# A change to a kernel

A Trainium2 kernel in Tile. Each change is traced through the code before it is run; then its result is given, and at the end why.

## The inputs

From the reference program:

~~~python
D_MODEL = 1024
BATCH = 1
SEQ = 512
DEPTH = 1
HEAD_DIM = 64
N_HEADS_A = 8
N_HEADS_B = 8
WIDTH_A = N_HEADS_A * HEAD_DIM
WIDTH_B = N_HEADS_B * HEAD_DIM
ROPE_DIM = HEAD_DIM // 4
ROPE_THETA = 500000.0
IDX_HEADS = 8
IDX_DIM = 64
TOPK_MAX = 256
BLOCK_Q = 128
D_FF = 4 * D_MODEL
EPS = 1e-6
IN_SPLITS = (WIDTH_A, WIDTH_A, WIDTH_A,
             WIDTH_B, WIDTH_B, WIDTH_B,
             IDX_HEADS * IDX_DIM, IDX_DIM,
             IDX_HEADS,
             D_MODEL, D_MODEL)
IN_COLS = sum(IN_SPLITS)
kernel_name = "hybrid_dsa_stickbreaking_sqrelu_block"
_drawn_inputs = setup_inputs
def setup_inputs(seed: int = 0) -> dict:
    key = jax.random.key(seed)
    ks = jax.random.split(key, 16)
    f32 = jnp.float32
    nrm = lambda k, shape, fan_in: jax.random.normal(k, shape, f32) * (fan_in ** -0.5)
    gain = lambda k: 1.0 + 0.05 * jax.random.normal(k, (DEPTH, D_MODEL), f32)
    return {
        "x": jax.random.normal(ks[0], (BATCH, SEQ, D_MODEL), f32),
        "c": jax.random.normal(ks[1], (BATCH, D_MODEL), f32),
        "w_ada": nrm(ks[2], (DEPTH, D_MODEL, 6 * D_MODEL), D_MODEL),
        "b_ada": 0.01 * jax.random.normal(ks[3], (DEPTH, 6 * D_MODEL), f32),
        "g_pre_mix": gain(ks[4]),
        "w_in": nrm(ks[5], (DEPTH, D_MODEL, IN_COLS), D_MODEL),
        "w_up_a": nrm(ks[6], (DEPTH, WIDTH_A, D_MODEL), WIDTH_A),
        "w_up_b": nrm(ks[7], (DEPTH, WIDTH_B, D_MODEL), WIDTH_B),
        "w_out": nrm(ks[8], (DEPTH, D_MODEL, D_MODEL), D_MODEL),
        "g_post_mix": gain(ks[9]),
        "g_pre_ffn": gain(ks[10]),
        "w_ff1": nrm(ks[11], (DEPTH, D_MODEL, D_FF), D_MODEL),
        "w_ff2": nrm(ks[12], (DEPTH, D_FF, D_MODEL), D_FF),
        "g_post_ffn": gain(ks[13]),
    }
def setup_inputs(seed=0):
    import zlib
    import numpy as np
    out = dict(_drawn_inputs(seed))
    spreads = {}
    factors = {'b_ada': 2.92}
    for name, (base, spread) in spreads.items():
        noise = np.random.default_rng([zlib.crc32(name.encode()), seed]).standard_normal(out[name].shape)
        drawn = base * np.exp(spread * noise) if base else spread * noise
        out[name] = __import__('jax').numpy.asarray(drawn.astype(out[name].dtype))
    for name, factor in factors.items():
        out[name] = (out[name] * factor).astype(out[name].dtype)
    return out
~~~

## The kernel

This version passes the check below. Parts that the changes do not touch are left out, as marked.

~~~python
from contextlib import ExitStack
import concourse.bass as bass
import concourse.tile as tile
from concourse import mybir
from concourse.masks import make_identity
F32 = mybir.dt.float32
F32R = mybir.dt.float32r
BF16 = mybir.dt.bfloat16
AF = mybir.ActivationFunctionType
ALU = mybir.AluOpType
AX = mybir.AxisListType
P = 128
D = 1024
L = 512
NT = L // P
KT = D // P
HD = 64
NH = 8
FF = 4096
MF = FF // P
TOPK = 128
EPS = 1e-6
VA1 = 512 - HD - NH
VREST = (512 - VA1 + 512) // 2
V_CUTS = ((0, 3), (3, 6), (6, 8))
IDX_SCALE = (HD ** -0.5) * (NH ** -0.5)
QK_SCALE = HD ** -0.5
FILL = -3.0e38
SENT = -3.4e38
OFF = -1.0e30
ISC0 = (0, 0, 256, 640)
# ... lines 32 to 38 stand in the diff
    nc = tc.nc
    es = ExitStack()
    with es:
        per = es.enter_context(tc.tile_pool(name="per", bufs=1))
        psum = es.enter_context(tc.tile_pool(name="psum", bufs=2, space=bass.MemoryType.PSUM))
        cnt = [0]
        def uid(name):
            cnt[0] += 1
# ... lines 47 to 54 stand in the diff
            ident0 = eye.tile([P, P], F32, name="ident0")
            make_identity(nc, ident0)
            nc.vector.tensor_copy(identr, ident0)
            nc.vector.tensor_copy(identb, ident0)
        ident = identr.bitcast(F32)
        strict = per.tile([P, P], BF16, name="strict")
        nc.gpsimd.memset(strict, 0.0)
        nc.gpsimd.affine_select(out=strict, in_=strict, pattern=[[-1, P]], compare_op=ALU.is_gt,
                                fill=OFF, base=0, channel_multiplier=1)
        zero = per.tile([P, 1], F32, name="zero")
        nc.gpsimd.memset(zero, 0.0)
        eps = per.tile([P, 1], F32, name="eps")
        nc.gpsimd.memset(eps, EPS)
        mod = per.tile([P, 48], F32, name="mod")
        g1 = per.tile([P, KT], F32, name="g1")
        g2 = per.tile([P, KT], F32, name="g2")
        ga = per.tile([P, 2 * KT], F32, name="ga")
        def stage(src, w=D):
            st = per.tile([P, D], F32, name=uid("st"), tag="st", bufs=3)
            nc.sync.dma_start(st[:, :w], src)
            return st
# ... lines 76 to 91 stand in the diff
            nc.vector.tensor_tensor(ga[:, i:i + 1], mod[:, j:j + 1], vec[:, g0:g0 + 1], op=ALU.mult)
        def bank(tag, dt=F32):
            return psum.tile([P, 512], dt, name=uid(tag), tag=tag, bufs=2)
        def mm(o, lhsT, rhs, start, stop):
            nc.tensor.matmul(o, lhsT, rhs, start=start, stop=stop)
        def mm3(o, s_hi, s_lo, m_hi, m_lo, first, last):
            mm(o, s_hi, m_hi, first, False)
            mm(o, s_hi, m_lo, False, False)
            mm(o, s_lo, m_hi, False, last)
        def small(w=1):
            return per.tile([P, w], F32, name=uid("sm"), tag=f"small{w}", bufs=12 if w == 1 else 4)
        def rstd_of(parts):
            r = parts[0]
            if len(parts) == 2:
                r = small()
                nc.vector.tensor_tensor(r, parts[0], parts[1], op=ALU.add)
            nc.scalar.activation(r, r, AF.Sqrt, scale=1.0 / D, bias=eps)
            nc.vector.reciprocal(r, r)
            return r
        flip = [0]
        def evac(dst, src):
            flip[0] += 1
            if flip[0] % 3:
                nc.scalar.activation(dst, src, AF.Copy)
            else:
                nc.vector.tensor_copy(dst, src)
        h_es = ExitStack()
        hpool = h_es.enter_context(tc.tile_pool(name="hT", bufs=1))
        hTh = [hpool.tile([P, L], F32R, name=f"hTh{k}") for k in range(KT)]
# ... lines 121 to 171 stand in the diff
                mm3(acc_q[t], hTh[k][:, ts], hTl[k][:, ts], hi[:, :512], lo[:, :512], k == 0, k == KT - 1)
            for t in range(3):
                ts = slice(t * P, (t + 1) * P)
                mm3(acc_k[t], hTh[k][:, ts], hTl[k][:, ts], kh, kl, k == 0, k == KT - 1)
        isc = slot("isc", a=1)[:, 0]
        kw = isc[:, 1152:1152 + NT * (HD + NH)].rearrange("p (t d) -> p t d", t=NT)
        for t in range(NT):
            nc.scalar.activation(qi[:, t], acc_q[t], AF.Copy)
        va = slot("va")
        def first_out(t, ps):
            nc.vector.tensor_copy(kw[:, t, :HD], ps[:, :HD])
            nc.vector.tensor_scalar(kw[:, t, HD:], ps[:, HD:HD + NH], IDX_SCALE, None, op0=ALU.mult)
            nc.scalar.activation(va[:, t, :VA1], ps[:, HD + NH:], AF.Copy)
        for t in range(NT):
            ps = acc_k[t] if t < 3 else bank("o")
# ... lines 187 to 194 stand in the diff
            n = NT * nh * 8
            v1, v2 = v[:, :, :, 0:8], v[:, :, :, 8:16]
            ra, rb = row("ra"), row("rb")
            a, b, d, e = (r[:, i * 256:i * 256 + n].rearrange("p (t h d) -> p t h d", t=NT, h=nh)
                          for r in (ra, rb) for i in range(2))
            nc.vector.tensor_tensor(a, v1, co, op=ALU.mult)
            nc.vector.tensor_tensor(b, v2, si, op=ALU.mult)
            nc.vector.tensor_tensor(d, v2, co, op=ALU.mult)
# ... lines 203 to 232 stand in the diff
            ps = bank("s")
            mm(ps[:, :n], q[:, b * P:(b + 1) * P], kk[:, 0, :n], True, False)
            mm(ps[:, :n], q[:, b * P:(b + 1) * P], kk[:, 1, :n], False, not more)
            return ps
        mask = tp.tile([P, 1280], BF16, name="mask")
        nc.gpsimd.memset(mask[:, :P], 0.0)
        nc.gpsimd.affine_select(out=mask[:, :P], in_=mask[:, :P], pattern=[[-1, P]], compare_op=ALU.is_ge,
                                fill=OFF, base=0, channel_multiplier=1)
# ... lines 241 to 253 stand in the diff
                        r = row("rel")
                        nc.scalar.activation(r[:, :n], ps[:, :n], AF.Relu)
                        dst = isc[:, ISC0[b]:ISC0[b] + n]
                        w = kw[:, b, HD + h:HD + h + 1]
                        if h == 0:
                            nc.vector.tensor_scalar(dst, r[:, :n], w, None, op0=ALU.mult)
                        else:
                            nc.vector.scalar_tensor_tensor(dst, r[:, :n], w, dst, op0=ALU.mult, op1=ALU.add)
                    yield
            for b in range(1, NT):
                dg = isc[:, ISC0[b] + b * P:ISC0[b] + (b + 1) * P]
                nc.gpsimd.affine_select(out=dg, in_=dg, pattern=[[-1, P]], compare_op=ALU.is_ge,
                                        fill=FILL, base=0, channel_multiplier=1)
            for i in range(TOPK // 8):
                for b in range(1, NT):
                    cur = isc[:, ISC0[b]:ISC0[b] + (b + 1) * P]
                    m8 = small(8)
                    nc.vector.max(out=m8, in_=cur)
                    nc.vector.match_replace(out=cur, in_to_replace=m8, in_values=cur, imm_value=SENT)
                yield
            for b in range(1, NT):
                n = (b + 1) * P
                nc.vector.tensor_scalar(mask[:, MSK0[b]:MSK0[b] + n], isc[:, ISC0[b]:ISC0[b] + n],
                                        -3.3e38, OFF, op0=ALU.is_gt, op1=ALU.mult)
            yield
        def attend(hp, qk, v_src, rows):
            pT = [pt_tile(e) for e in range(2)]
            for b in range(NT):
                n = (b + 1) * P
                for e in range(2):
                    p = rows(qk[e][0], qk[e][1], b)
                    ps = bank("tr")
                    for j in range(b + 1):
                        nc.tensor.transpose(ps[:, j * P:(j + 1) * P], p[:, j * P:(j + 1) * P], ident)
                    src = ps[:, :n].rearrange("p (j q) -> p j q", q=P)
                    dst = pT[e][:, b * P:b * P + (b + 1) * PT_STRIDE].rearrange("p (j q) -> p j q", q=PT_STRIDE)[:, :, :P] \
                        if b * P + (b + 1) * PT_STRIDE <= PT_WORDS else None
                    if dst is None:
                        evac(pT[e][:, b * P:b * P + b * PT_STRIDE].rearrange("p (j q) -> p j q", q=PT_STRIDE)[:, :, :P], src[:, :b])
                        evac(pT[e][:, b * P + b * PT_STRIDE:b * P + b * PT_STRIDE + P], src[:, b])
                    else:
                        evac(dst, src)
                yield
            o = bank("o")
            for j in range(NT):
                for e in range(2):
                    h = 2 * hp + e
                    mm(o[e * HD:(e + 1) * HD, j * P:], v_src[:, j, h * HD:(h + 1) * HD],
                       pT[e][:, j * PT_STRIDE + j * P:j * PT_STRIDE + L], j == 0, j == NT - 1)
            return o
        def rows_a(q, kk, b):
            n = (b + 1) * P
            ps = scores(q, kk, b)
            nm, sm = small(), small()
            p = row("p")
            nc.vector.tensor_tensor_reduce(out=p[:, :n], in0=ps[:, :n], in1=mask[:, MSK0[b]:MSK0[b] + n], scale=-1.0,
                                           scalar=3.0e38, op0=ALU.add, op1=ALU.min, accum_out=nm)
            nc.scalar.activation(p[:, :n], p[:, :n], AF.Exp, scale=-1.0, bias=nm, accum_out=sm)
            nc.vector.reciprocal(sm, sm)
            nc.vector.tensor_scalar(p[:, :n], p[:, :n], sm, None, op0=ALU.mult)
            return p
        def rows_b(q, kk, b):
            n = (b + 1) * P
            ps = scores(q, kk, b, True)
            mm(ps[:, b * P:n], identb, strict, False, True)
            a, be = row("a"), row("be")
            nc.scalar.activation(a[:, :n], ps[:, :n], AF.Sigmoid, scale=-1.0)
            nc.scalar.activation(be[:, :n], ps[:, :n], AF.Sigmoid)
            nc.vector.tensor_tensor_scan(a[:, n - 1::-1], a[:, n - 1::-1], zero.to_broadcast([P, n]), 1.0,
                                         op0=ALU.mult, op1=ALU.add)
            nc.vector.tensor_tensor(be[:, :n - 1], be[:, :n - 1], a[:, 1:n], op=ALU.mult)
            return be
        tens = {}
        def cols_T(src):
            hi, lo = wload(src)
            ps = bank("mm")
            for k in range(KT):
                cs = slice(k * P, (k + 1) * P)
# ... lines 332 to 339 stand in the diff
                nc.scalar.activation(qq[r, e], ps[r], AF.Copy, scale=QK_SCALE)
                nc.vector.scalar_tensor_tensor(qq[o, e], ps[r], QK_SCALE, qq[r, e].bitcast(F32), op0=ALU.mult, op1=ALU.subtract)
            yield
            ps = cols_T(w_b[2 * hp + 1])
            for e in range(2):
                r, o = slice(e * HD, (e + 1) * HD), slice((1 - e) * HD, (2 - e) * HD)
                nc.scalar.activation(kk[r, 2 * e], ps[r], AF.Copy)
                nc.scalar.activation(kk[o, 2 * e + 1], ps[r], AF.Copy)
                nc.vector.tensor_tensor(kk[r, 2 * e + 1], ps[r], kk[r, 2 * e].bitcast(F32), op=ALU.subtract)
# ... lines 349 to 368 stand in the diff
            for i, (k0, k1) in enumerate(V_CUTS):
                w = (k1 - k0) * VREST
                ws.append(wload(w_v[g, i, :, :w], w))
                if i < 2:
                    yield
            for t in range(NT):
                ts = slice(t * P, (t + 1) * P)
                ps = bank("mm")
                for i, (k0, k1) in enumerate(V_CUTS):
                    hi, lo = ws[i]
                    for k in range(k0, k1):
                        cs = slice((k - k0) * VREST, (k - k0 + 1) * VREST)
                        mm3(ps[:, :VREST], hTh[k][:, ts], hTl[k][:, ts], hi[:, cs], lo[:, cs], k == 0, k == KT - 1)
                for dst, d0, s0, w in outs:
                    nc.scalar.activation(dst[:, t, d0:d0 + w], ps[:, s0:s0 + w], AF.Copy)
            yield
        def main_stream():
            tens["vb"] = vb = slot("vb")
# ... lines 387 to 407 stand in the diff
                while f"b{hp}" not in tens:
                    yield "wait"
                o = yield from attend(hp, tens[f"b{hp}"], tens["vb"], rows_b)
# ... lines 411 to 426 stand in the diff
            yield from attn_b()
            while not done["idx"]:
                yield "wait"
            yield from attn_a()
        done = {"idx": False}
        idx, mix = indexer(), mixers()
        def step(g, n):
            for _ in range(n):
                try:
                    if next(g) == "wait":
                        return True
# ... lines 438 to 447 stand in the diff
            pass
        t_es.close()
        m_es = ExitStack()
        mp = m_es.enter_context(tc.tile_pool(name="merged", bufs=1, side="right"))
        mgh = [mp.tile([P, L], F32R, name=f"mgh{m}") for m in range(KT)]
        mgl = [mp.tile([P, L], F32R, name=f"mgl{m}") for m in range(KT)]
# ... lines 454 to 461 stand in the diff
            sgb, ta = gsl[:, 2 * (m % 2)], gsl[:, 2 * (m % 2) + 1]
            nc.scalar.activation(sgb, pg, AF.Sigmoid)
            hi, lo = wload(w_up[m])
            pa, pb = bank("s"), bank("o")
            for ps, oh, ol, c0 in ((pb, obh, obl, 512), (pa, tens["oah"], tens["oal"], 0)):
                for k in range(4):
# ... lines 468 to 473 stand in the diff
            ada_cols(32 + m)
            scaled_gain(g2[:, m:m + 1], 32 + m, 64 + m)
            ada_cols(24 + m)
        u_es.close()
        h_es.close()
        def gain_rows(gb, c0):
            for n in range(2):
                ps = bank("tr")
                for i in range(4):
                    m = c0 + 4 * n + i
                    nc.tensor.transpose(ps[:, i * P:(i + 1) * P], ga[:, m:m + 1].to_broadcast([P, P]), ident)
                nc.scalar.activation(gb[:, n * 512:(n + 1) * 512], ps, AF.Copy)
        def residual(pool, ys, xt, gb, done_half):
            jk = pool.tile([P, 512], BF16, name=uid("jk"), tag="jk")
            yg = pool.tile([P, D], F32, name=uid("yg"), tag="yg", bufs=2)
            parts = []
            for n in range(2):
                cs = slice(n * 512, (n + 1) * 512)
                ss = small()
                nc.scalar.activation(jk, ys[n], AF.Square, accum_out=ss)
                nc.vector.tensor_tensor(yg[:, cs], ys[n], gb[:, cs], op=ALU.mult)
                parts.append(ss)
            r = rstd_of(parts)
            for n in range(2):
                cs = slice(n * 512, (n + 1) * 512)
                nc.vector.scalar_tensor_tensor(xt[:, cs], yg[:, cs], r, xt[:, cs], op0=ALU.mult, op1=ALU.add)
                done_half(n, cs)
        x1p = es.enter_context(tc.tile_pool(name="x1p", bufs=1))
# ... lines 502 to 507 stand in the diff
        h2l = h2p.tile([P, KT, L], F32R, name="h2l")
        w_es = ExitStack()
        wp = w_es.enter_context(tc.tile_pool(name="wres", bufs=1))
        ga1b = wp.tile([P, D], F32, name="ga1b")
        gain_rows(ga1b, 0)
        wo = []
        for k in range(KT):
            if k < WBUF:
                wo.append(wload(w_out[k]))
            else:
                st = stage(w_out[k])
                hi = wp.tile([P, D], F32R, name=f"woh{k}")
                lo = wp.tile([P, D], F32R, name=f"wol{k}")
                split(hi, lo, st)
                wo.append((hi, lo))
        for t in range(NT):
            ts = slice(t * P, (t + 1) * P)
            tag = ("mm", "s")[t % 2]
            ys = [bank(tag), bank(tag)]
            for n in range(2):
                cs = slice(n * 512, (n + 1) * 512)
                for k in range(KT):
                    hi, lo = wo[k]
                    mm3(ys[n], mgh[k][:, ts], mgl[k][:, ts], hi[:, cs], lo[:, cs], k == 0, k == KT - 1)
            sq = []
            def half_sq(n, cs):
                jk = wp.tile([P, 512], BF16, name=uid("jk"), tag="jk")
                ss = small()
                nc.scalar.activation(jk, x1[t][:, cs], AF.Square, accum_out=ss)
                sq.append(ss)
            residual(wp, ys, x1[t], ga1b, half_sq)
            r = rstd_of(sq)
            xn = wp.tile([P, D], F32, name=uid("xn"), tag="yg", bufs=2)
            for n in range(2):
                nc.vector.tensor_scalar(xn[:, n * 512:(n + 1) * 512], x1[t][:, n * 512:(n + 1) * 512], r, None, op0=ALU.mult)
                pt = bank("tr")
# ... lines 544 to 546 left out
                hf = wp.tile([P, 4, P], F32, name=uid("h2f"), tag="h2f", bufs=2)
                ks = slice(4 * n, 4 * n + 4)
                nc.vector.tensor_tensor(hf, pt.rearrange("p (a b) -> p a b", a=4),
                                        g2[:, ks].unsqueeze(2).to_broadcast([P, 4, P]), op=ALU.mult)
                nc.vector.tensor_tensor(hf, hf, mod[:, 24 + 4 * n:28 + 4 * n].unsqueeze(2).to_broadcast([P, 4, P]), op=ALU.add)
                split(h2h[:, ks, ts], h2l[:, ks, ts], hf)
        w_es.close()
        m_es.close()
        u2p = es.enter_context(tc.tile_pool(name="u2p", bufs=1, side="right"))
        u2 = [u2p.tile([P, L], F32, name=f"u2_{m}") for m in range(MF)]
        f2p = es.enter_context(tc.tile_pool(name="f2p", bufs=1, side="right"))
        ga2b = f2p.tile([P, D], F32, name="ga2b")
        def ff1(m, w, t0, t1):
            hi, lo = w
            ps = bank(("mm", "s", "o")[cnt[0] % 3])
            cs = slice(t0 * P, t1 * P)
            for k in range(KT):
                ws = slice(k * P, (k + 1) * P)
                mm3(ps[:, cs], hi[:, ws], lo[:, ws], h2h[:, k, cs], h2l[:, k, cs], k == 0, k == KT - 1)
            nc.scalar.activation(u2[m][:, cs], ps[:, cs], AF.Relu)
            nc.vector.tensor_tensor(u2[m][:, cs], u2[m][:, cs], u2[m][:, cs], op=ALU.mult)
        ws = [wload(w_ff1[m]) for m in range(EARLY)]
        for h in range(2):
            for m in range(EARLY):
                ff1(m, ws[m], 2 * h, 2 * h + 2)
        for m in range(EARLY, MF):
            ff1(m, wload(w_ff1[m]), 0, NT)
            if m < EARLY + KT:
                i = m - EARLY
                ada_cols(40 + i)
                gated_gain(KT + i, 40 + i, 72 + i)
        gain_rows(ga2b, KT)
        accs = [[bank(tag), bank(tag)] for tag in ("tr", "mm", "s", "o")]
        def ff2(t, k, uw, ns):
            (uh, ul), (hi, lo) = uw
            ts = slice(t * P, (t + 1) * P)
            f, l = k == 0, k == MF - 1
            for s, w, first, last in ((uh, hi, f, False), (uh, lo, False, False), (ul, hi, False, l)):
                for n in ns:
                    mm(accs[t][n], s[:, ts], w[:, n * 512:(n + 1) * 512], first, last)
        def operands(k):
            w = wload(w_ff2[k])
            uh = f2p.tile([P, L], F32R, name=uid("uh"), tag="uh", bufs=5)
            ul = f2p.tile([P, L], F32R, name=uid("ul"), tag="ul", bufs=5)
            split(uh, ul, u2[k])
            return (uh, ul), w
        for k in range(MF - LAST):
            uw = operands(k)
            for t in range(NT):
                ff2(t, k, uw, (0, 1))
        uws = [operands(k) for k in range(MF - LAST, MF)]
        ov = out.rearrange("(t p) d -> t p d", p=P)
        for t in range(NT):
            for n in range(2):
                for i in range(LAST):
                    ff2(t, MF - LAST + i, uws[i], (n,))
            def store(n, cs):
                (nc.sync, nc.scalar)[n].dma_start(ov[t][:, cs], x1[t][:, cs])
            residual(f2p, accs[t], x1[t], ga2b, store)
        h2_es.close()
_OUT = ((L, D), "float32")
def _tiles(w, cols=P):
    import numpy as np
# ... lines 610 to 618 stand in the diff
    w_in = a["w_in"][0]
    cut = np.cumsum([0, 512, 512, 512, 512, 512, 512, 512, 64, 8, 1024, 1024])
    qa, ka, va, qb, kb, vb, qi, ki, wi, gta, gtb = (w_in[:, cut[i]:cut[i + 1]] for i in range(11))
    first = np.concatenate([qi, ki, wi, va[:, :VA1]], axis=1).reshape(KT, P, D)
    rest = np.concatenate([va[:, VA1:], vb], axis=1).reshape(KT, P, 2, VREST)
    w_v = np.zeros((2, 3, P, 3 * VREST), np.float32)
    for g in range(2):
        for i, (k0, k1) in enumerate(V_CUTS):
            w_v[g, i, :, :(k1 - k0) * VREST] = rest[k0:k1, :, g].transpose(1, 0, 2).reshape(P, (k1 - k0) * VREST)
    cols = lambda v: v.reshape(-1, P).T
    vecs = np.concatenate([cols(a["b_ada"][0]), cols(a["g_pre_mix"][0]), cols(a["g_post_mix"][0]),
                           cols(a["g_pre_ffn"][0]), cols(a["g_post_ffn"][0])], axis=1)
    pos = np.arange(L, dtype=np.float32)
    inv = (np.float32(500000.0) ** (-np.arange(0, 16, 2, dtype=np.float32) / np.float32(16))).astype(np.float32)
    ang = pos[:, None] * inv[None, :]
    rope = np.concatenate([np.cos(ang), np.sin(ang)], axis=1).reshape(NT, P, 16).transpose(1, 0, 2)
    arrays = {
        "x": a["x"][0],
        "c": a["c"],
        "ada": a["w_ada"][0].T.reshape(48, P, D),
        "vecs": vecs,
        "rope": rope,
# ... lines 641 to 647 stand in the diff
        "w_ff1": _tiles(a["w_ff1"][0]),
        "w_ff2": a["w_ff2"][0].reshape(MF, P, D),
    }
    return {k: np.ascontiguousarray(v) for k, v in arrays.items()}
def kernel(**inputs):
    import numpy as np
    import concourse.bacc as bacc
    from concourse.bass_utils import run_bass_kernel_spmd
    arrays = _layout(inputs)
    nc = bacc.Bacc("TRN2", target_bir_lowering=False, num_devices=1)
    feeds, args = {}, []
    for name, v in arrays.items():
        feeds[f"in_{name}_dram"] = v
        args.append(nc.dram_tensor(f"in_{name}_dram", v.shape, mybir.dt.from_np(v.dtype), kind="ExternalInput").ap())
    args.append(nc.dram_tensor("out_0_dram", _OUT[0], mybir.dt.from_np(np.dtype(_OUT[1])), kind="ExternalOutput").ap())
    with tile.TileContext(nc) as tc:
        layer_kernel(tc, *args)
    r = run_bass_kernel_spmd(nc, [feeds], core_ids=[0])
    return r.results[0]["out_0_dram"].reshape(1, L, D)
~~~

## The check

Each version is built for the chip and then run in the instruction-level simulator with its race detector on. The run must end, and the outputs must be finite and agree with the reference within bounds. A version can fail by a data race, a semaphore race, a deadlock, NaN or inf, wrong values, a read of memory that it has not written, or a refusal by the build. The simulator fills memory that was never written with NaN and refuses most reads of bytes that still belong to an earlier tile. Tile gives a tile its slot at its first write; tiles of one tag take their slots in the order in which the code first writes them, while other ready work may be reordered; a deadlock over slots is found when the kernel is built. The race detector takes semaphore waits and drains, with what follows from them, as order. Queue order serves between TensorE's matmuls and transposes, except in the row-tile case below; on another engine it does not order a compute instruction's write after an earlier compute instruction's read, whatever the distance. It also counts as data races, when nothing orders them, two engines on one PSUM bank and 32-partition quadrant, reads included; two matmuls from different row tiles of one tiling mode into one bank and quadrant; and two Pool instructions in which different Q7 cores both read or both write the same 16 partitions, the cores being counted from each operand's start partition. A wait on an engine's compute instruction covers its earlier compute instructions. Most reads of SBUF or PSUM bytes last written under another tensor's name are refused, padding included.

## Change 1, to the kernel above

~~~diff
--- before.py
+++ after.py
@@ -32,7 +32,7 @@
 MSK0 = (0, 128, 384, 768)
 PT_STRIDE = 384
 PT_WORDS = 3 * PT_STRIDE + L
-WBUF = 5
+WBUF = 4
 LAST = 4
 EARLY = 4
 def layer_kernel(tc, x, c, ada, vecs, rope, w_first, w_v, w_b, w_a, w_gate, w_up, w_out, w_ff1, w_ff2, out):
@@ -47,8 +47,11 @@
             return f"{name}_{cnt[0]}"
         cb = per.tile([P, D], F32, name="cb")
         vec = per.tile([P, 80], F32, name="vec")
-        nc.sync.dma_start(cb, c.partition_broadcast(P))
-        nc.gpsimd.dma_start(vec, vecs)
+        nc.scalar.dma_start(vec, vecs)
+        ropet = per.tile([P, NT, 16], F32, name="ropet")
+        nc.scalar.dma_start(ropet, rope)
+        ones = per.tile([1, P], F32, name="ones")
+        nc.gpsimd.memset(ones, 1.0)
         identr = per.tile([P, P], F32R, name="identr")
         identb = per.tile([P, P], BF16, name="identb")
         with tc.tile_pool(name="eye", bufs=1) as eye:
@@ -76,16 +79,19 @@
         def split(dst_hi, dst_lo, src):
             nc.scalar.activation(dst_hi, src, AF.Copy)
             nc.vector.tensor_tensor(dst_lo, src, dst_hi.bitcast(F32), op=ALU.subtract)
+        wmore = []
+        turn = [0]
         def wload(src, w=D):
             st = stage(src, w)
-            hi = per.tile([P, D], F32R, name=uid("whi"), tag="whi", bufs=WBUF)
-            lo = per.tile([P, D], F32R, name=uid("wlo"), tag="wlo", bufs=WBUF)
+            pool, tag, nb = per, "", WBUF
+            if wmore:
+                turn[0] = (turn[0] + 1) % (WBUF + 1)
+                if turn[0] == 0:
+                    pool, tag, nb = wmore[0], "x", 1
+            hi = pool.tile([P, D], F32R, name=uid("whi"), tag="whi" + tag, bufs=nb)
+            lo = pool.tile([P, D], F32R, name=uid("wlo"), tag="wlo" + tag, bufs=nb)
             split(hi[:, :w], lo[:, :w], st[:, :w])
             return hi, lo
-        def ada_cols(j):
-            st = stage(ada[j])
-            nc.vector.tensor_tensor_reduce(out=st, in0=st, in1=cb, scale=1.0, scalar=vec[:, j:j + 1],
-                                           op0=ALU.mult, op1=ALU.add, accum_out=mod[:, j:j + 1])
         def scaled_gain(dst, j, g0):
             nc.vector.scalar_tensor_tensor(dst, mod[:, j:j + 1], 1.0, vec[:, g0:g0 + 1], op0=ALU.add, op1=ALU.mult)
         def gated_gain(i, j, g0):
@@ -121,51 +127,66 @@
         hTl = [hpool.tile([P, L], F32R, name=f"hTl{k}") for k in range(KT)]
         u_es = ExitStack()
         up = u_es.enter_context(tc.tile_pool(name="u8", bufs=1))
-        t_es = ExitStack()
-        tp = t_es.enter_context(tc.tile_pool(name="tmp", bufs=1, side="right"))
         def slot(name, dt=F32, a=4):
-            t = up.tile([P, 2048], dt, name=uid(name), tag="u8", bufs=8)
+            t = up.tile([P, 2048], dt, name=uid(name), tag="u8", bufs=6)
             return t.rearrange("p (a b) -> p a b", a=a)
-        def row(name, dt=F32):
-            return tp.tile([P, 512], dt, name=uid(name), tag="row", bufs=4)
-        def pt_tile(e):
-            return tp.tile([P, PT_WORDS], F32, name=uid("pT"), tag=f"pT{e}")
+        def half_slot(name, dt=F32):
+            return up.tile([P, 1024], dt, name=uid(name), tag="u4", bufs=4)
+        s_es = ExitStack()
+        sp = s_es.enter_context(tc.tile_pool(name="start", bufs=1, side="right"))
+        crow = sp.tile([1, D], F32, name="crow")
+        nc.sync.dma_start(crow, c)
+        def first_ada(j):
+            st = sp.tile([P, D], F32, name=uid("sa"), tag="sa", bufs=6)
+            nc.sync.dma_start(st, ada[j])
+            return st
+        def ada_dot(j, st):
+            nc.vector.tensor_tensor_reduce(out=st, in0=st, in1=cb, scale=1.0, scalar=vec[:, j:j + 1],
+                                           op0=ALU.mult, op1=ALU.add, accum_out=mod[:, j:j + 1])
+        def ada_cols(j):
+            ada_dot(j, stage(ada[j]))
         xs = [slot(f"xs{i}", a=2) for i in range(2)]
         xv = x.rearrange("(t p) d -> t p d", p=P)
-        csig = pt_tile(0)
-        nc.scalar.activation(csig[:, :D], cb, AF.Sigmoid)
-        nc.vector.tensor_mul(cb, cb, csig[:, :D])
+        first = [first_ada(8), first_ada(0)]
         for t in range(NT):
             nc.sync.dma_start(xs[t // 2][:, t % 2, :], xv[t])
-        ropet = tp.tile([P, NT, 16], F32, name="ropet")
-        nc.gpsimd.dma_start(ropet, rope)
-        junk = pt_tile(1)
+        csig = sp.tile([P, D], F32, name="csig")
+        for i in range(2):
+            cs = slice(i * 512, (i + 1) * 512)
+            ps = bank("tr")
+            mm(ps, ones, crow[:, cs], True, True)
+            nc.scalar.activation(csig[:, cs], ps, AF.Sigmoid)
+            nc.vector.tensor_tensor(cb[:, cs], ps, csig[:, cs], op=ALU.mult)
+        warm = small()
+        nc.scalar.activation(warm, csig[:, D - 1:], AF.Sqrt)
+        junk = sp.tile([P, D], BF16, name="junk")
         for t in range(NT):
             xt = xs[t // 2][:, t % 2, :]
             ss = small()
-            nc.scalar.activation(junk[:, :D], xt, AF.Square, accum_out=ss)
+            nc.scalar.activation(junk, xt, AF.Square, accum_out=ss)
             r = rstd_of([ss])
             nc.vector.tensor_scalar(xt, xt, r, None, op0=ALU.mult)
         qi = slot("qi")
         k_hi = [slot("kwh", F32R) for _ in range(2)]
-        k_lo = [slot("kwl", F32R) for _ in range(2)]
+        k_lo = [half_slot("kwl", F32R).rearrange("p (a b) -> p a b", a=2) for _ in range(4)]
         acc_q = [bank("mm"), bank("mm"), bank("s"), bank("s")]
         acc_k = [bank("o"), bank("o"), bank("tr")]
         for k in range(KT):
-            ada_cols(8 + k)
-            ada_cols(k)
+            sc, sh = first if k == 0 else (first_ada(8 + k), first_ada(k))
+            ada_dot(8 + k, sc)
+            ada_dot(k, sh)
             scaled_gain(g1[:, k:k + 1], 8 + k, 48 + k)
             pt = bank("tr")
             for t in range(NT):
                 nc.tensor.transpose(pt[:, t * P:(t + 1) * P], xs[t // 2][:, t % 2, k * P:(k + 1) * P], ident)
-            hf = row("hf")
+            hf = sp.tile([P, L], F32, name=uid("hf"), tag="hf", bufs=2)
             nc.scalar.activation(hf, pt, AF.Identity, scale=g1[:, k:k + 1], bias=mod[:, k:k + 1])
             split(hTh[k], hTl[k], hf)
             st = stage(w_first[k])
             hi = per.tile([P, D], F32R, name=uid("whi"), tag="whi", bufs=WBUF)
             lo = per.tile([P, D], F32R, name=uid("wlo"), tag="wlo", bufs=WBUF)
             split(hi[:, :512], lo[:, :512], st[:, :512])
-            kh, kl = k_hi[k // 4][:, k % 4], k_lo[k // 4][:, k % 4]
+            kh, kl = k_hi[k // 4][:, k % 4], k_lo[k // 2][:, k % 2]
             split(kh, kl, st[:, 512:])
             for t in range(NT):
                 ts = slice(t * P, (t + 1) * P)
@@ -187,8 +208,15 @@
             if t == 3:
                 ts = slice(t * P, (t + 1) * P)
                 for k in range(KT):
-                    mm3(ps, hTh[k][:, ts], hTl[k][:, ts], k_hi[k // 4][:, k % 4], k_lo[k // 4][:, k % 4], k == 0, k == KT - 1)
+                    mm3(ps, hTh[k][:, ts], hTl[k][:, ts], k_hi[k // 4][:, k % 4], k_lo[k // 2][:, k % 2], k == 0, k == KT - 1)
             first_out(t, ps)
+        s_es.close()
+        t_es = ExitStack()
+        tp = t_es.enter_context(tc.tile_pool(name="tmp", bufs=1, side="right"))
+        def row(name, dt=F32):
+            return tp.tile([P, 512], dt, name=uid(name), tag="row", bufs=4)
+        def pt_tile(e):
+            return tp.tile([P, PT_WORDS], F32, name=uid("pT"), tag=f"pT{e}")
         def do_rope(v, nh):
             co = ropet[:, :, None, 0:8].to_broadcast([P, NT, nh, 8])
             si = ropet[:, :, None, 8:16].to_broadcast([P, NT, nh, 8])
@@ -203,30 +231,34 @@
             nc.vector.tensor_tensor(e, v1, si, op=ALU.mult)
             nc.vector.tensor_tensor(v1, a, b, op=ALU.subtract)
             nc.vector.tensor_tensor(v2, d, e, op=ALU.add)
-        def q_parts(src, hp):
+        def q_parts(src):
             s = tp.tile([P, NT, 2, 2, HD], F32R, name=uid("qs"), tag="qs")
-            v = src[:, :, hp * P:(hp + 1) * P].rearrange("p t (h d) -> p t h d", h=2)
-            split(s[:, :, :, 0, :], s[:, :, :, 1, :], v)
+            split(s[:, :, :, 0, :], s[:, :, :, 1, :], src.rearrange("p t (h d) -> p t h d", h=2))
             return s
         def k_parts(v, nh):
             s = tp.tile([P, NT, 2, 3, HD], F32R, name=uid("ks"), tag="ks")
             split(s[:, :, :nh, 0, :], s[:, :, :nh, 1, :], v)
             nc.scalar.activation(s[:, :, :nh, 2, :], s[:, :, :nh, 0, :].bitcast(F32), AF.Copy)
             return s
-        def q_stack(s, e):
-            q = tp.tile([P, L], F32R, name=uid("qT"), tag="qT", bufs=2)
+        def q_pair():
+            return tp.tile([P, 2, L], F32R, name=uid("qT"), tag="qT", bufs=2)
+        def k_pair():
+            return tp.tile([P, 4, L], F32R, name=uid("kT"), tag="kT", bufs=2)
+        def turned(dst, blocks):
             ps = bank("tr", F32R)
             for t in range(NT):
-                nc.tensor.transpose(ps[:, t * P:(t + 1) * P], s[:, t, e].rearrange("p a d -> p (a d)"), identr)
-            evac(q, ps.bitcast(F32))
+                nc.tensor.transpose(ps[:, t * P:(t + 1) * P], blocks(t), identr)
+            evac(dst, ps.bitcast(F32))
+        def q_stacks(s):
+            q = q_pair()
+            for e in range(2):
+                turned(q[:, e], lambda t: s[:, t, e].rearrange("p a d -> p (a d)"))
             return q
-        def k_stack(s, e):
-            kk = tp.tile([P, 2, L], F32R, name=uid("kT"), tag="kT", bufs=2)
-            for i in range(2):
-                ps = bank("tr", F32R)
-                for t in range(NT):
-                    nc.tensor.transpose(ps[:, t * P:(t + 1) * P], s[:, t, e, i:i + 2].rearrange("p a d -> p (a d)"), identr)
-                evac(kk[:, i], ps.bitcast(F32))
+        def k_stacks(s, nh):
+            kk = k_pair()
+            for e in range(nh):
+                for i in range(2):
+                    turned(kk[:, 2 * e + i], lambda t: s[:, t, e, i:i + 2].rearrange("p a d -> p (a d)"))
             return kk
         def scores(q, kk, b, more=False):
             n = max(256, (b + 1) * P)
@@ -241,13 +273,13 @@
         def indexer():
             do_rope(kw[:, :, None, :HD], 1)
             do_rope(qi.rearrange("p t (h d) -> p t h d", h=NH), NH)
-            kk = k_stack(k_parts(kw[:, :, None, :HD], 1), 0)
+            kk = k_stacks(k_parts(kw[:, :, None, :HD], 1), 1)[:, 0:2]
             yield
             for hp in range(NH // 2):
-                s = q_parts(qi, hp)
+                qp = q_stacks(q_parts(qi[:, :, hp * P:(hp + 1) * P]))
                 for e in range(2):
                     h = 2 * hp + e
-                    q = q_stack(s, e)
+                    q = qp[:, e]
                     for b in range(1, NT):
                         n = (b + 1) * P
                         ps = scores(q, kk, b)
@@ -332,8 +364,8 @@
                 mm3(ps, hi[:, cs], lo[:, cs], hTh[k], hTl[k], k == 0, k == KT - 1)
             return ps
         def pair_b(hp):
-            qq = slot("qB", F32R)
-            kk = slot("kB", F32R)
+            qq = q_pair()
+            kk = k_pair()
             ps = cols_T(w_b[2 * hp])
             for e in range(2):
                 r, o = slice(e * HD, (e + 1) * HD), slice((1 - e) * HD, (2 - e) * HD)
@@ -349,20 +381,21 @@
                 nc.vector.tensor_copy(kk[o, 2 * e], kk[r, 2 * e + 1].bitcast(F32))
             tens[f"b{hp}"] = [(qq[:, e], kk[:, 2 * e:2 * e + 2]) for e in range(2)]
             yield
-        def project(dst, chunks, scale):
+        def project(dst, c0, scale):
             ws = []
-            for i in range(4):
-                ws.append(wload(w_a[chunks + i]))
-                if i < 3:
+            for i in range(2):
+                ws.append(wload(w_a[c0 + i]))
+                if i == 0:
                     yield
             for t in range(NT):
                 ts = slice(t * P, (t + 1) * P)
                 ps = bank("mm")
                 for k in range(KT):
-                    hi, lo = ws[k // 2]
-                    cs = slice((k % 2) * 512, (k % 2 + 1) * 512)
-                    mm3(ps, hTh[k][:, ts], hTl[k][:, ts], hi[:, cs], lo[:, cs], k == 0, k == KT - 1)
-                nc.scalar.activation(dst[:, t], ps, AF.Copy, scale=scale)
+                    hi, lo = ws[k // 4]
+                    cs = slice((k % 4) * 256, (k % 4 + 1) * 256)
+                    mm3(ps[:, :256], hTh[k][:, ts], hTl[k][:, ts], hi[:, cs], lo[:, cs], k == 0, k == KT - 1)
+                nc.scalar.activation(dst[:, t], ps[:, :256], AF.Copy, scale=scale)
+            do_rope(dst.rearrange("p t (h d) -> p t h d", h=4), 4)
             yield
         def project_v(g, outs):
             ws = []
@@ -387,21 +420,21 @@
             r = 512 - VA1
             yield from project_v(0, ((va, VA1, 0, r), (vb, 0, r, VREST - r)))
             yield from project_v(1, ((vb, VREST - r, 0, VREST),))
+            tens["sga"] = [slot("sga") for _ in range(2)]
             for hp in range(NH // 2):
                 yield from pair_b(hp)
-            for name, c0, sc in (("qa", 0, QK_SCALE), ("ka", 4, 1.0)):
-                tens[name] = slot(name)
-                yield from project(tens[name], c0, sc)
-                do_rope(tens[name].rearrange("p t (h d) -> p t h d", h=NH), NH)
-            tens["a"] = True
-            yield
-            tens["sga"] = [slot("sga") for _ in range(2)]
-            for m in range(KT):
-                ps = cols_T(w_gate[m])
-                nc.scalar.activation(tens["sga"][m // 4][:, m % 4], ps, AF.Copy)
-                ada_cols(16 + m)
-                gated_gain(m, 16 + m, 56 + m)
-                yield
+                for m in (2 * hp, 2 * hp + 1):
+                    ps = cols_T(w_gate[m])
+                    nc.scalar.activation(tens["sga"][m // 4][:, m % 4], ps, AF.Copy)
+                    ada_cols(16 + m)
+                    gated_gain(m, 16 + m, 56 + m)
+                    yield
+            for g in range(2):
+                qa = half_slot("qa").rearrange("p (t d) -> p t d", t=NT)
+                ka = half_slot("ka").rearrange("p (t d) -> p t d", t=NT)
+                yield from project(qa, 4 * g, QK_SCALE)
+                yield from project(ka, 4 * g + 2, 1.0)
+                tens[f"a{g}"] = (qa, ka)
         def attn_b():
             tens["ob"] = slot("ob")
             for hp in range(NH // 2):
@@ -411,16 +444,17 @@
                 nc.scalar.activation(tens["ob"][:, hp], o, AF.Copy)
                 yield
         def attn_a():
-            while "a" not in tens:
-                yield "wait"
             oah = tens["oah"] = slot("oah", F32R)
             oal = tens["oal"] = slot("oal", F32R)
             for hp in range(NH // 2):
-                qs = q_parts(tens["qa"], hp)
-                ks = k_parts(tens["ka"][:, :, hp * P:(hp + 1) * P].rearrange("p t (h d) -> p t h d", h=2), 2)
-                qk = [(q_stack(qs, e), k_stack(ks, e)) for e in range(2)]
+                while f"a{hp // 2}" not in tens:
+                    yield "wait"
+                qa, ka = tens[f"a{hp // 2}"]
+                cs = slice((hp % 2) * P, (hp % 2 + 1) * P)
+                q = q_stacks(q_parts(qa[:, :, cs]))
+                kk = k_stacks(k_parts(ka[:, :, cs].rearrange("p t (h d) -> p t h d", h=2), 2), 2)
                 yield
-                o = yield from attend(hp, qk, va, rows_a)
+                o = yield from attend(hp, [(q[:, e], kk[:, 2 * e:2 * e + 2]) for e in range(2)], va, rows_a)
                 split(oah[:, hp], oal[:, hp], o)
                 yield
         def mixers():
@@ -438,10 +472,12 @@
                 except StopIteration:
                     return False
             return True
-        for _ in main_stream():
+        plan = ([(2, 0)] * 5 + [(1, 0)] * 3 + [(1, 1), (1, 2)] * 8 + [(1, 2)] * 2 + [(1, 3)] * 4)
+        for i, _ in enumerate(main_stream()):
+            a, b = plan[min(i, len(plan) - 1)]
             if not done["idx"]:
-                done["idx"] = not step(idx, 2)
-            step(mix, 3)
+                done["idx"] = not step(idx, a)
+            step(mix, b)
         while not done["idx"]:
             done["idx"] = not step(idx, 1)
         while step(mix, 1):
@@ -454,8 +490,6 @@
         obh, obl = slot("obh", F32R), slot("obl", F32R)
         for i in range(4):
             split(obh[:, i], obl[:, i], tens["ob"][:, i])
-        for i in range(2):
-            nc.scalar.activation(tens["sga"][i], tens["sga"][i], AF.Sigmoid)
         gsl = slot("mrg")
         for m in range(KT):
             pg = cols_T(w_gate[KT + m])
@@ -468,6 +502,8 @@
                     cs = slice(c0 + k * P, c0 + (k + 1) * P)
                     mm3(ps, hi[:, cs], lo[:, cs], oh[:, k], ol[:, k], k == 0, k == 3)
             nc.vector.tensor_tensor(sgb, pb, sgb, op=ALU.mult)
+            sga = tens["sga"][m // 4][:, m % 4]
+            nc.scalar.activation(sga, sga, AF.Sigmoid)
             nc.vector.tensor_tensor(ta, pa, tens["sga"][m // 4][:, m % 4], op=ALU.mult)
             nc.vector.tensor_tensor(sgb, sgb, ta, op=ALU.add)
             split(mgh[m], mgl[m], sgb)
@@ -502,6 +538,7 @@
         x1 = [x1p.tile([P, D], F32, name=f"x1_{t}") for t in range(NT)]
         for t in range(NT):
             nc.gpsimd.dma_start(x1[t], xv[t])
+        wmore.append(x1p)
         h2_es = ExitStack()
         h2p = h2_es.enter_context(tc.tile_pool(name="h2p", bufs=1))
         h2h = h2p.tile([P, KT, L], F32R, name="h2h")
@@ -610,9 +647,9 @@
     k, n = w.shape
     return np.ascontiguousarray(
         w.reshape(k // P, P, n // cols, cols).transpose(2, 1, 0, 3).reshape(n // cols, P, (k // P) * cols))
-def _pairs(w):
+def _quads(w):
     import numpy as np
-    return np.ascontiguousarray(w.reshape(4, 2, P, 512).transpose(0, 2, 1, 3).reshape(4, P, 1024))
+    return np.ascontiguousarray(w.reshape(2, 4, P, 256).transpose(0, 2, 1, 3).reshape(2, P, D))
 def _layout(inputs):
     import numpy as np
     a = {k: np.asarray(v) for k, v in inputs.items()}
@@ -641,7 +678,7 @@
         "w_first": first,
         "w_v": w_v,
         "w_b": np.stack([_tiles(qb), _tiles(kb)], axis=1).reshape(8, P, D),
-        "w_a": np.concatenate([_pairs(qa), _pairs(ka)], axis=0),
+        "w_a": np.concatenate([_quads(w[:, g * 256:(g + 1) * 256]) for g in range(2) for w in (qa, ka)], axis=0),
         "w_gate": np.concatenate([_tiles(gta), _tiles(gtb)], axis=0),
         "w_up": np.concatenate([_tiles(a["w_up_a"][0]), _tiles(a["w_up_b"][0])], axis=2),
         "w_out": a["w_out"][0].reshape(KT, P, D),
~~~

### Trace

Step 1. The hunks, in the diff's order.
- `WBUF` goes from 5 to 4 (tags `whi`/`wlo`, and the split of `wo`).
- The broadcast load of `c` goes; `vec` and `ropet` load on the scalar queue; `ropet` moves to `per`; `ones` [1,128] is new.
- `wload` takes every fifth pair from `wmore[0]` once that list is filled, tags `whix`/`wlox`, one buffer.
- `slot` drops from 8 to 6 buffers of tag `u8`; `half_slot` adds 4 buffers of 4 KiB, tag `u4`.
- Pool `start` is new on the right side; `tmp` opens after it closes.
- `cb` is made from a K=1 matmul into `tr` banks.
- `k_lo` becomes four half slots.
- q and k stacks become pairs under tags `qT` and `kT`, which `pair_b` also uses.
- `project` works on 256 columns; `_quads` replaces `_pairs`.
- Gates interleave with `pair_b`; `plan` paces the streams; `sga` gets its sigmoid inside the merge loop.
- `wmore.append(x1p)`.

Step 2. Start-up. `mm(ps, ones, crow[:, cs], True, True)` has `ones` [1,128] and `crow` [1,512], both F32 in SBUF at partition 0, and a 512-word output, one bank. `ones` is written by the memset and `crow` by the DMA. ScalarE then reads `ps`, and VectorE reads it with one PSUM input. The engine pair on one bank is ordered by Tile's dependencies, since the second also needs `csig`. The tr tiles are first written as csig half 0, half 1, pt(0), acc_k[2], pt(1); only acc_k[2] stays long, so one tr bank keeps turning. `warm` takes the square root of a sigmoid, which is positive. This part closes.

Step 3. Space with `tmp` open.
- per: cb 4096, vec 320, ropet 256, ones 512, identities and strict 1024, little tiles about 400, st 12288, whi and wlo 32768, small tags about 512: about 52200.
- hT 32768, u8 49152, u4 16384.
- tmp: row 8192, pT 13312, mask 2560, qs 4096, ks 6144, qT 8192, kT 16384 = 58880.
The total is about 209400 against about 212,800, so it fits. The FF phase is per 52200, x1p with the extra pair 24576, h2 32768, u2 65536, f2p 33792: about 208900, which fits too.

Step 4. Weights. `_quads` gives chunk i, column block j, the rows of k = 4i+j, and `project` reads `ws[k // 4]` at `(k % 4) * 256`. k=0 is chunk 0 block 0, k=5 is chunk 1 block 1, k=7 is chunk 1 block 3. The list order g, then (qa, ka), gives starts 0, 2, 4, 6, matching `4 * g` and `4 * g + 2`. Values agree.

Step 5. Weight buffers. `project_v` holds 3 of 4. In `wo` the four `wload` calls make `turn` 1 to 4, all in `per`; `ws` of the FF then gets turn 0 (x1p), 1, 2, 3. The last four `operands` hold 4 of 5. No cycle shows here.

Step 6. Does `plan` let a reader come after the writer that wants its slot? The main stream yields 6 times in `project_v`, 16 times in the pairs with gates, 8 times in `project`: 30 in all. Indexer steps 1 to 9 (keys and eight heads) lie in trips 0 to 4, so `qi` and the indexer's kT are last read before `pair_b(0)` at trips 6 and 7. The 26th step, the mask, falls at trip 20. Pair 2 wants pair 0's qT at trip 14; head pair 0's last scores are at trip 10. Pair 3 wants pair 1's at trip 18; those scores end at trip 13. `"a0"` appears at trip 26, and `attn_a` waits until then. The qT and kT tags turn freely.

Step 7. Tag `u8`, six slots, in first-write order: xs0, xs1, kwh0, kwh1, qi, isc fill six. va takes an xs slot after the transposes of k=7, and vb the other. sga0 is first written at trip 8, ob at trip 11, sga1 at trip 16; they take kwh0, kwh1 and qi's slots. Now isc, va, vb, sga0, ob and sga1 are live: six. oah and oal are written in `attn_a`, after the mask has released isc and `attn_b` has released vb. Live then: va, sga0, sga1, ob, oah, oal. This is full, but nothing is stuck so far.

Step 8. After the streams: `obh, obl = slot("obh", F32R), slot("obl", F32R)` and `split(obh[:, i], obl[:, i], tens["ob"][:, i])`. Which slots remain? va was last read by `attn_a`, so its slot goes to obh at the ScalarE copy. Live: sga0, sga1, ob, oah, oal, obh, which is six of six. obl now needs a seventh slot for `nc.vector.tensor_tensor(dst_lo, src, ...)`. Who could release one?
- sga0 and sga1 are read in the loop over m by `nc.vector.tensor_tensor(ta, pa, tens["sga"][m // 4]...)`.
- oah and oal are read by the mm3 calls for `pa`.
- obh is read by the mm3 calls for `pb`.
- ob is read by the very subtraction that writes obl, with `src = tens["ob"][:, i]`, i from 0 to 3.

Step 9. Can reordering free one? The `sga` readers need `pa`, which only needs oah and oal and could in principle go ahead. But `gsl = slot("mrg")` is the next `u8` tile after obl; `ta` and `sgb` live in it, and tiles of one tag are first written in code order. So no sga reader can run before obl has its slot. oah's and oal's last readers, at m=7, need `pa` banks freed by reads that write `ta`, again in mrg. ob's release needs obl. Every candidate depends on obl's slot, so the wait is circular. The old count of 8 held exactly sga0, sga1, ob, oah, oal, obh, obl and mrg; the new tag `u4` cannot lend its slots, as it is a separate tag.

Step 10. Remaining place: the half slots. Four k_lo tiles are followed by qa, ka for g=0 and g=1, four again, each reusing a slot freed after the t=3 matmuls. `do_rope` with nh=4 uses 128 words of each 256-word half row. These close.

Step 11. Weighing. Start-up, space, weight order and pacing all close. One fault stands: at the split of `ob`, obl asks for a seventh `u8` slot out of six while its own source holds one and all other holders wait behind it. This holds on every schedule, and a slot deadlock is found when the kernel is built, ahead of any simulation. The forecast is a deadlock.

Verdict before the run: it deadlocks (chance of passing: 4 in 100).

### Result

The version deadlocked.

~~~text
DeadlockException: Deadlock detected!
Tile mm_747_3743 (needed by I-3744, InstMatmult from kernel.py::102) is waiting for a slot of tag 'mm' of pool 'psum' (bufs=2); all of that tag's slots are held by mm_725_3589, mm_736_3666.
Tile whi_756_3816 (needed by I-3818, InstActivation from kernel.py::80) is waiting for a slot of tag 'whi' of pool 'per' (bufs=4); all of that tag's slots are held by whi_727_3617, whi_738_3694, whi_745_3739, whi_749_3771.
Tile st_770_3923 (needed by I-3924, InstDMACopy from kernel.py::77) is waiting for a slot of tag 'st' of pool 'per' (bufs=3); all of that tag's slots are held by st_755_3814, st_759_3846, st_766_3891.
Tile obl_720_3573 (needed by I-3575, InstTensorTensor from kernel.py::81) is waiting for a slot of tag 'u8' of pool 'u8' (bufs=6); all of that tag's slots are held by oah_458_2354, oal_459_2355, ob_214_1243, obh_719_3572, sga_188_1102, sga_189_1103.
Tile o_752_3776 (needed by I-3777, InstMatmult from kernel.py::102) is waiting for a slot of tag 'o' of pool 'psum' (bufs=2); all of that tag's slots are held by o_730_3622, o_741_3699.
Tile s_751_3775 (needed by I-3789, InstMatmult from kernel.py::102) is waiting for a slot of tag 's' of pool 'psum' (bufs=2); all of that tag's slots are held by s_729_3621, s_740_3698.
If the tiles on a line above must be live at the same time, raise bufs= for their tag or give some of them another tag.
  line 700, in kernel: with tile.TileContext(nc) as tc:
~~~

## Trying a fix

Steps 8 and 9 found this fault: `obl_720_3573` waits for tag `u8` (bufs=6), held by `oah_458_2354`, `oal_459_2355`, `ob_214_1243`, `obh_719_3572`, `sga_188_1102` and `sga_189_1103`. The four `u4` slots are idle there, so `obh` and `obl` can be two half slots each, leaving `va`'s slot to `mrg`.

~~~diff
--- before.py
+++ after.py
@@ -488,7 +488,9 @@
         mgh = [mp.tile([P, L], F32R, name=f"mgh{m}") for m in range(KT)]
         mgl = [mp.tile([P, L], F32R, name=f"mgl{m}") for m in range(KT)]
-        obh, obl = slot("obh", F32R), slot("obl", F32R)
+        obh, obl = ([half_slot(name, F32R).rearrange("p (a b) -> p a b", a=2) for _ in range(2)]
+                    for name in ("obh", "obl"))
+        oah, oal = ([tens[name][:, 2 * i:2 * i + 2] for i in range(2)] for name in ("oah", "oal"))
         for i in range(4):
-            split(obh[:, i], obl[:, i], tens["ob"][:, i])
+            split(obh[i // 2][:, i % 2], obl[i // 2][:, i % 2], tens["ob"][:, i])
         gsl = slot("mrg")
         for m in range(KT):
@@ -498,8 +500,8 @@
             hi, lo = wload(w_up[m])
             pa, pb = bank("s"), bank("o")
-            for ps, oh, ol, c0 in ((pb, obh, obl, 512), (pa, tens["oah"], tens["oal"], 0)):
+            for ps, oh, ol, c0 in ((pb, obh, obl, 512), (pa, oah, oal, 0)):
                 for k in range(4):
                     cs = slice(c0 + k * P, c0 + (k + 1) * P)
-                    mm3(ps, hi[:, cs], lo[:, cs], oh[:, k], ol[:, k], k == 0, k == 3)
+                    mm3(ps, hi[:, cs], lo[:, cs], oh[k // 2][:, k % 2], ol[k // 2][:, k % 2], k == 0, k == 3)
             nc.vector.tensor_tensor(sgb, pb, sgb, op=ALU.mult)
             sga = tens["sga"][m // 4][:, m % 4]
~~~

Tag `u8` then holds `sga` twice, `ob`, `oah`, `oal` and `mrg`: six of six. Tag `u4` holds four halves, each free once `q_parts` and `k_parts` have read `qa` and `ka`. Each half keeps two blocks of 512 words, so `k // 2` and `k % 2` name the same data as before. No space is added. What remains is a fault that the deadlock hid, in the `wmore` phase or in a race; both look closed, so a pass is likely. Chance of passing: 86 in 100.

The patched version passed the check.

The pass confirms the slot count and that no second fault was hidden in the `wmore` phase or in a race that the check would find; the patched version was not run on a chip. The patch cures the fault for the check. It adds no space and keeps `bufs=6`. The "six of six" above counts `ob` and `mrg` together, but these two need not be live together: once `ob` is split, the merge loop keeps five tiles of tag `u8` live, `sga` twice, `oah`, `oal` and `mrg`. The hunks ran only together, so none is proven alone.

## Why change 1 failed

The rule that decides the case: a tag must give as many slots as it has tiles live together. It rests on the message, with the check's statement that tiles of one tag are first written in code order. At the split seven tiles must be live together: `sga` twice, `ob`, `oah`, `oal`, `obh` and `obl`. In the passing kernel, `bufs=8` left room for `mrg` besides, though `mrg` could also wait for the slot of `ob`; the eight that step 9 counts is what the tag could hold, not what the merge needs.

On a chip. The build stops while the instructions are being ordered, so no program exists and nothing reaches a chip.

The trace in hindsight. The forecast was right. Step 8 decided it, and step 9 supplies the circle.

Step 9 is false in "no sga reader can run before obl has its slot", and "The `sga` readers need `pa`" does not hold for all of them. The added `nc.scalar.activation(sga, sga, AF.Sigmoid)` reads `sga` and touches none of `pa`, `obl` and `mrg`. Only the last reader, the multiply into `ta`, is blocked, and that one decides the release, so the circle stands.

The space totals of step 3 and the trips of step 6 recount correctly. The failing build settled the slots; the start-up, weight order and pacing are borne out by the patched version, which keeps those lines and passed.

To carry over. When a change lowers `bufs` of a shared tag, list the tiles of that tag live at every later phase, including phases whose lines the diff leaves alone, and count the destination of a split while its source is still held. Where a tile must wait for a slot, at least one holder must have a last access that needs neither that tile nor a later one of the same tag.
